# A change to a kernel

A Trainium2 kernel in Tile for eight cores. Each change is traced through the code before it is run; then its result is given, and at the end why.

## The inputs

From the reference program:

~~~python
D_MODEL = 1024
BATCH = 1
SEQ = 512
DEPTH = 1
HEAD_DIM = 64
NSA_HEADS = D_MODEL // 2 // HEAD_DIM
NSA_KV_GROUPS = 2
CMP_BLOCK = 32
CMP_STRIDE = 16
CMP_HIDDEN = 256
SEL_BLOCK = 64
SEL_TOPN = 16
NSA_WINDOW = 512
SWA_HEADS = D_MODEL // 2 // HEAD_DIM
SWA_KV_HEADS = 2
SWA_WINDOW = 128
REL_BUCKETS = 32
REL_MAX_DIST = 128
MEM_LEN = 256
XATTN_HEADS = 4
XATTN_HEAD_DIM = D_MODEL // XATTN_HEADS
D_FF = ((8 * D_MODEL // 3 + 127) // 128) * 128
NSA_WIDTH = NSA_HEADS * HEAD_DIM
NSA_KV_WIDTH = NSA_KV_GROUPS * HEAD_DIM
SWA_WIDTH = SWA_HEADS * HEAD_DIM
SWA_KV_WIDTH = SWA_KV_HEADS * HEAD_DIM
IN_WIDTH = NSA_WIDTH + 6 * NSA_KV_WIDTH + 3 * NSA_HEADS + SWA_WIDTH + 2 * SWA_KV_WIDTH + 2 * D_MODEL
Q_BLOCK = 128
EPS = 1e-6
NEG_INF = -1e30
FORCE = 1e4
kernel_name = 'hybrid_nsa_swa_sink_macaron_layer'
~~~

The reference program's inputs, by name, type and shape, before any split over the cores:

~~~text
x: bfloat16 [1, 512, 1024]
mem: bfloat16 [1, 256, 1024]
norm_ffn1: bfloat16 [1, 1024]
w1_gate: bfloat16 [1, 1024, 2816]
w1_up: bfloat16 [1, 1024, 2816]
w1_down: bfloat16 [1, 2816, 1024]
norm_mix: bfloat16 [1, 1024]
w_in: bfloat16 [1, 1024, 4120]
cmp_pe_k: bfloat16 [1, 32, 64]
cmp_w1_k: bfloat16 [1, 2048, 256]
cmp_w2_k: bfloat16 [1, 256, 64]
cmp_pe_v: bfloat16 [1, 32, 64]
cmp_w1_v: bfloat16 [1, 2048, 256]
cmp_w2_v: bfloat16 [1, 256, 64]
attn_sinks: bfloat16 [1, 8]
rel_bias: bfloat16 [32, 16]
w_up_a: bfloat16 [1, 512, 1024]
w_up_b: bfloat16 [1, 512, 1024]
w_out: bfloat16 [1, 1024, 1024]
norm_xattn: bfloat16 [1, 1024]
norm_mem: bfloat16 [1, 1024]
w_xq: bfloat16 [1, 1024, 1024]
w_xkv: bfloat16 [1, 1024, 2048]
w_xo: bfloat16 [1, 1024, 1024]
norm_ffn2: bfloat16 [1, 1024]
w2_gate: bfloat16 [1, 1024, 2816]
w2_up: bfloat16 [1, 1024, 2816]
w2_down: bfloat16 [1, 2816, 1024]
norm_final: bfloat16 [1024]
~~~

## The kernel

This version passes the check below. Parts that the changes do not touch are left out, as marked.

~~~python
import math
from contextlib import ExitStack
import numpy as np
import ml_dtypes
import concourse.bass as bass
from concourse import mybir
BF = mybir.dt.bfloat16
F32 = mybir.dt.float32
H = mybir.dt.float16
ACT = mybir.ActivationFunctionType
ALU = mybir.AluOpType
AX = mybir.AxisListType
GROUPS = [list(range(8))]
ALL = ("core_a", "core_b", "hbm")
D = 1024
EPS = 1e-6
NEG = -1e30
TABW = 1024
# ... lines 19 to 38 left out
def _tables():
    bf = ml_dtypes.bfloat16
    one = np.zeros((8, 33, 2, TABW), np.float32)
# ... lines 42 to 49 left out
    sel = np.zeros((128, 3, 2, 4), np.float32)
# ... lines 51 to 54 left out
        for half in range(2):
            tok = 8 * (half * 32 + rows % 32) + c
            cv[c, :, half] = tok >= 31
    rep = np.zeros((128, 2, 128), np.float32)
    for half in range(2):
        rep[half * 32 + rows % 32, half, rows] = 1.0
    cst = np.concatenate([np.eye(128), np.kron(np.eye(4), np.eye(32)[::-1]), rep.reshape(128, 256), sel.reshape(128, 24)], axis=1)
    return one.reshape(8, 33, 2 * TABW).astype(bf), cst.astype(bf), cv.astype(bf)
def kernel(tc, ins, outs, dbg=None):
    nc = tc.nc
    V, A, PE, G, SP = nc.vector, nc.scalar, nc.tensor, nc.gpsimd, nc.sync
    one_np, cst_np, cv_np = _tables()
    cst_d = nc.inline_tensor(cst_np, name="c_pack")
# ... lines 68 to 72 left out
    with ExitStack() as es:
        es.enter_context(tc.manual_schedule())
        sb = es.enter_context(tc.sbuf_pool(name="sb", bufs=1))
        wk = es.enter_context(tc.sbuf_pool(name="wk", bufs=2))
        dr = es.enter_context(tc.tile_pool(name="dr", bufs=1, space=bass.MemoryType.DRAM))
        pp = es.enter_context(tc.psum_pool(name="pp", bufs=6))
        pt = es.enter_context(tc.psum_pool(name="pt", bufs=2))
        def S(name, shape, dt=BF, tag=None, bufs=1):
            return sb.tile(shape, dt, name=name, tag=tag or name, bufs=bufs)
        def PS(shape, dt=F32):
            return pp.tile(shape, dt, name="ps", tag="ps")
        def PT(shape, dt=BF):
            return pt.tile(shape, dt, name="pst", tag="pst")
        def preload(f):
            A.preload_act_table(f)
        def fmaj(k):
            return W[k].rearrange("(k p) n -> p k n", p=128)
        x = ins["x"][0]
        xall = S("xall", [128, 4, D], tag="xall")
        xt = [xall[:, t, :] for t in range(4)]
        xv = x.rearrange("(p t) d -> p t d", t=4)
# ... lines 94 to 104 stand in the diff
            G.dma_start(out=rows[8 * n:8 * n + 8, :], in_=src.rearrange("(k p) -> k p", p=128))
        for n, k in enumerate(["cmp_pe_k", "cmp_pe_v"]):
            G.dma_start(out=rows[40 + 2 * n:42 + 2 * n, :], in_=W[k].rearrange("(m q) d -> m (q d)", q=2))
        relaug = S("relaug", [33, 16])
        V.memset(relaug[:], 1.0)
        G.dma_start(out=relaug[0:32, :], in_=ins["rel_bias"][:, :])
        sink_bf = S("sinkbf", [128, 2])
        sk = ins["attn_sinks"][0]
        with nc.allow_non_contiguous_dma(reason="tiny"):
            for h in range(4):
                G.dma_start(out=sink_bf[32 * h:32 * h + 32, :], in_=bass.AP(sk.tensor, h, [[0, 32], [4, 2]]))
# ... lines 116 to 127 left out
        onehot = S("onehot", [33, 2 * TABW], tag="ka")
# ... lines 129 to 131 left out
        SP.dma_start(out=xo_own[:], in_=x.rearrange("(i s) d -> s i d", s=8)[bass.ds(pid, 1)].squeeze(0))
        cval = S("cval", [128, 2])
        SP.dma_start(out=cval[:], in_=cv_d[bass.ds(pid, 1), :, :].squeeze(0))
        mema = S("mema", [128, 2, D], tag="xall")
        memt = [mema[:, t, :] for t in range(2)]
        SP.dma_start(out=mema[:], in_=ins["mem"][0].rearrange("(t p) d -> p t d", p=128))
# ... lines 138 to 144 left out
        SP.dma_start(out=wAB[:, :, 512:1280], in_=win[:, :, 512:1280])
        SP.dma_start(out=wC[:, :, 536:792], in_=win[:, :, 1816:2072])
# ... lines 147 to 149 left out
        def fence(ap):
            SP.dma_start(out=(fence_d if ap.dtype == BF else fence_h)[0:1, 8 * nf[0]:8 * nf[0] + 8], in_=ap)
            nf[0] += 1
        ones = S("ones", [128, 128])
        V.memset(ones[:], 1.0)
        epst = S("epst", [128, 1], F32)
        V.memset(epst[:], EPS)
        idh = S("idh", [128, 128], H)
        id32 = S("id32", [128, 128])
        g1F = S("g1F", [128, 8], F32)
        gF = S("gF", [128, 40], F32)
        gT = S("gT", [128, 44])
# ... lines 162 to 171 stand in the diff
            ss = S(f"ss{n}", [128, len(tiles)], F32)
            for t, xx in enumerate(tiles):
                junk = S(f"jk{n}{t}", [128, D], tag=f"jk{t % 2}")
                if t % 2 == 0:
                    A.activation(junk[:], xx, ACT.Square, accum_out=ss[:, t:t + 1])
                else:
                    V.scalar_tensor_tensor(junk[:], xx, 1.0, xx, ALU.mult, ALU.mult, accum_out=ss[:, t:t + 1])
            return ss
        def rdiag(ss, n, nt):
            rt = S(f"rt{n}", [128, nt], F32)
            A.activation(rt[:], ss[:], ACT.Sqrt, bias=epst[:], scale=1.0 / D)
            rr = S(f"rr{n}", [128, nt], F32)
            V.reciprocal(rr[:], rt[:])
            dg = [wk.tile([128, 128], H, name=f"dg{t}", tag=f"dg{t}", bufs=1) for t in range(nt)]
            for t in range(nt):
                V.tensor_scalar(dg[t][:], ident, rr[:, t:t + 1], None, ALU.mult)
            return dg
        def tmul(tiles, dg, n, dst, ncols):
            for ft in range(8):
                ps = PS([128, ncols])
                for t in range(len(tiles)):
                    PE.matmul(ps[:, 128 * t:128 * t + 128], tiles[t][:, 128 * ft:128 * ft + 128], dg[t][:], start=True, stop=True)
                if ft % 2:
                    A.activation(dst[:, ft, :], ps[:], ACT.Copy, scale=gcol(n)[:, ft:ft + 1])
                else:
                    V.tensor_scalar(dst[:, ft, :], ps[:], gcol(n)[:, ft:ft + 1], None, ALU.mult)
        hT = S("hT", [128, 8, 512], H, tag="hT")
        ss0 = sumsq(xt, 0)
        gps1 = PT([128, 8])
        PE.transpose(gps1[:], rows1[:], ident[0:8, 0:8])
        warm(8)
        dg0 = rdiag(ss0, 0, 4)
        V.tensor_copy(g1F[:], gps1[:])
# ... lines 205 to 216 stand in the diff
                                      start=(k == 0), stop=(k == 7))
                return pg
            def silu(pg, ms):
                for m in ms:
                    z = sizes[m]
# ... lines 222 to 233 stand in the diff
            with tc.collective(replica_groups=GROUPS, shared_outs=[rvt[:]], sems=2) as cc:
                incs = []
                for p in range(2):
                    pss = [PS([128, 512]) for _ in range(4)]
                    for k in ((0, 1), (2,)):
                        for f4 in range(4):
                            ft = 4 * p + f4
                            for kk in k:
                                PE.matmul(pss[f4][:], wd[:sizes[kk], kk, 128 * ft:128 * ft + 128], act[:sizes[kk], kk, :],
                                          start=(kk == 0), stop=(kk == 2))
                    for f4 in range(4):
                        src = tv(pss[f4][:])
                        if f4 % 2 == 0:
                            A.copy(sv(part[p][:, :, f4, :]), src)
                        else:
                            V.tensor_copy(sv(part[p][:, :, f4, :]), src)
                    incs.append(cc.remote_dma_broadcast_einops(
                        recv[p], part[p][:].rearrange("p s f i -> p s (f i)"),
                        remote_sem=cc.sems[p], rearrange="R p S f -> S p R f"))
                for p in range(2):
                    cc.wait_inc(cc.sems[p], incs[p], acquire=[recv[p]])
            return recv
        tab = S("tab", [8, 2, TABW], tag="va")
        tabd = dr.tile([8, 2, TABW], BF, name="tabd")
        NK = [256, 512]
# ... lines 259 to 265 stand in the diff
            V.tensor_scalar(id32[:], ident, FS, None, ALU.mult)
            V.tensor_copy(gT[:], gps[:])
            V.tensor_copy(gF[:], gps[:, 0:40])
            V.tensor_copy(kcS[:, :, :, 62], gT[:, 40:44].rearrange("p (j m) -> p j m", j=2))
# ... lines 270 to 296 stand in the diff
        psm = PS([128, 256])
        for k in range(8):
            PE.matmul(psm[:], wkv[:, k, 0, :], memT[:, k, :], start=(k == 0), stop=(k == 7))
        A.copy(kvo[:, 0:256], psm[:])
        psm2 = PS([128, 2, 128])
        for t in range(2):
# ... lines 303 to 318 stand in the diff
            rt = wk.tile([128, 64], F32, name="frt", tag="frt")
            A.activation(rt[:], ps[:], ACT.Sqrt, bias=epst[:], scale=1.0 / D)
            if nxt is not None:
                preload(nxt)
            rr = wk.tile([128, 64], F32, name="frr", tag="frr")
            V.reciprocal(rr[:], rt[:])
            for p in range(2):
# ... lines 326 to 346 stand in the diff
            for k in range(8):
                PE.matmul(psk[:, j, :], wt[:, k, c0:c0 + 128], h2[:, k, :], start=(k == 0), stop=(k == 7))
        kown = S("kown", [128, 320], H)
        V.tensor_copy(kown[:], psk[:].rearrange("p j i -> p (j i)"))
        psv = PS([64, 384])
        for j, (wt, c0) in enumerate([(wAB, 896), (wAB, 1152), (wC, 664)]):
            for k in range(8):
                PE.matmul(psv[:, 128 * j:128 * j + 128], h2[:, k, :], wt[:, k, c0:c0 + 128], start=(k == 0), stop=(k == 7))
        vown = S("vown", [64, 384], H)
        V.tensor_copy(vown[:], psv[:])
        ka = S("ka", [128, 8, 320], H)
        va = S("va", [128, 4, 384], H)
        with tc.collective(replica_groups=GROUPS, shared_outs=[ka[:], va[:]], sems=2) as cc:
            i0 = cc.remote_dma_broadcast_einops(ka[:], kown[:], remote_sem=cc.sems[0], repeat="R p f -> S p R f")
            i1 = cc.remote_dma_broadcast_einops(va[:], vown[:], remote_sem=cc.sems[1], repeat="R (a i) c -> S (i R) a c", sizes={"i": 16, "a": 4})
            cc.wait_inc(cc.sems[0], i0, acquire=[ka[:]])
            cc.wait_inc(cc.sems[1], i1, acquire=[va[:]])
        def qproj(nm, wt, c0):
            psq = PS([128, 4, 64])
            for m in range(4):
                for g in range(2):
                    for k in range(8):
                        PE.matmul(psq[64 * g:64 * g + 64, m, :], wt[:, k, c0 + 256 * g + 64 * m:c0 + 256 * g + 64 * m + 64],
                                  h2[:, k, :], start=(k == 0), stop=(k == 7))
            q = S(nm, [128, 2, 4, 32], H)
            V.tensor_scalar(q[:], psq[:].rearrange("p m (a i) -> p a m i", a=2), 0.125, None, ALU.mult)
            return q
        qb = qproj("qb", wC, 24)
        psg = PS([64, 24])
        for k in range(8):
            PE.matmul(psg[:], h2[:, k, :], wC[:, k, 0:24], start=(k == 0), stop=(k == 7))
# ... lines 378 to 401 stand in the diff
                         in_=W["w_in"][:, 2072 + D * j:2072 + D * j + D].rearrange("(k p) (c n) -> c p k n", p=128, c=8)[bass.ds(pid, 1)].squeeze(0))
        late = []
        def pace(dst, src, probe):
            SP.dma_start(out=dst, in_=src)
            late.append(probe)
            if len(late) >= 2:
                fence(late[-2])
        wup = S("wup", [128, 2, 4, D], tag="r1")
        for j, k in ((1, "w_up_b"), (0, "w_up_a")):
            pace(wup[:, j], fmaj(k), wup[0:1, j, 0:1, 0:8])
        wout = S("wout", [128, 8, D], tag="w1")
        wxq = S("wxq", [128, 8, D])
        wxo = S("wxo", [128, 8, D])
        for wt, k in ((wout, "w_out"), (wxq, "w_xq"), (wxo, "w_xo")):
            for hh in range(2):
# ... lines 417 to 422 stand in the diff
        vc = S("vc", [31, 2, 64], H)
        NMT = S("nmt", [128, 4, 4], F32)
        DEN = S("dent", [128, 4, 4], F32)
        SCT = S("sct", [128, 4, 4], F32)
        def kview(g, j, k0, n):
            return ka[64 * g:64 * g + 64, :, 64 * j + k0 // 8:64 * j + (k0 + n) // 8].rearrange("p r i -> p i r")
        def stage1(u):
            br, half, g = u
            hg = 2 * half + g
            if br == 3:
                q, n, kmov = qb, NK[half] - KB0[half], kview(g, 4, KB0[half], NK[half] - KB0[half])
                bi = bias[1][g][:, 512 - n:512]
            elif br == 0:
                n = 15 if half == 0 else 31
                q, kmov = qa, kcT[64 * g:64 * g + 64, :n]
                b0 = 512 - NK[half] + 31
                bi = bias[0][g][:, b0:b0 + 16 * (n - 1) + 1:16]
            else:
                n = NK[half]
                q, kmov = qa, kview(g, 1 + br, 0, n)
                bi = bias[0][g][:, 512 - n:512]
            ps = PS([128, 512])
            PE.matmul(ps[:, :n], idrev, bi, start=True, stop=False)
            PE.matmul(ps[:, :n], q[64 * g:64 * g + 64, half].rearrange("p m i -> p (m i)"), kmov, start=False, stop=True)
            nm = NMT[:, hg, br:br + 1]
            V.tensor_reduce(nm, ps[:, :n], AX.X, ALU.max, negate=True)
            if br == 3:
# ... lines 450 to 459 stand in the diff
            w = min(n, 128)
            tp = PT([128, 4, 128], H)
# ... lines 462 to 468 stand in the diff
            return pT, nb
        def stage3(u, pT, nb, oo):
            br, half, g = u
            for b in range(nb):
                if br == 0:
                    n = 15 if half == 0 else 31
                    PE.matmul(oo, pT[:n, b, :], vc[:n, g, :], start=True, stop=True, skip_group_check=True)
                else:
                    kb, c0 = {1: (0, 0), 2: (0, 128), 3: (KB0[half] // 128, 256)}[br]
                    PE.matmul(oo, pT[:, b, :], va[:, kb + b, c0 + 64 * g:c0 + 64 * g + 64], start=(b == 0), stop=(b == nb - 1),
                              skip_group_check=True)
        def finish(o16, half, g, oT):
            for par in range(2):
                PE.matmul(oT[64 * par:64 * par + 64, 2 * g:2 * g + 2, 32 * half:32 * half + 32], o16[:],
                          idh[:].rearrange("p (a b i) -> p b a i", a=2, b=2)[:, par], start=True, stop=True, skip_group_check=True)
        ooB = PS([128, 4, 64])
        ooA = [PS([128, 2, 3, 64]) for _ in range(2)]
        pipe = []
        def push(u, done):
            pipe.append([u, done, stage1(u)])
            if len(pipe) >= 2:
                e = pipe[-2]
                e[2] = stage2(e[0], *e[2])
            if len(pipe) >= 3:
                e = pipe[-3]
                e[1](e[0], *e[2])
        def flush():
            e = pipe[-1]
            e[2] = stage2(e[0], *e[2])
            for e in pipe[-2:]:
                e[1](e[0], *e[2])
            pipe.clear()
        def doneB(u, pT, nb):
            br, half, g = u
            stage3(u, pT, nb, ooB[:, 2 * half + g, :])
# ... lines 504 to 512 stand in the diff
                    G.tensor_copy(kcS[64 * p:64 * p + 64, j, :, 31 * g:31 * g + 31],
                                  ka[64 * g:64 * g + 64, bass.ds((pidg % 2) * 4 + p, 2, 2), bass.ds(pidg // 2 + 64 * j, 31, 2)])
        cpart = S("cpart", [128, 4, 64], H)
        cB = S("cB", [128, 8, 256], H, tag="part1")
        hB = S("hB", [128, 8, 512], H, tag="hT")
# ... lines 518 to 525 stand in the diff
                    for m in range(2):
# ... lines 527 to 575 stand in the diff
                PE.matmul(psc[64 * g:64 * g + 64, :], cw2[:, 0, ht, :], hid[:, ht, g, :], start=(ht == 0), stop=(ht == 1))
        V.tensor_scalar(kcT[:], psc[:], 0.5, None, ALU.mult)
        psw = PS([31, 2, 64])
        for g in range(2):
# ... lines 580 to 632 stand in the diff
                PE.matmul(pss[64 * (hd % 2):64 * (hd % 2) + 64, hd // 2, :], qx[:, 2 * hd + k, :], mkv[:, 2 * hd + k, 0:256],
                          start=(k == 0), stop=(k == 1))
# ... lines 635 to 641 stand in the diff
            A.activation(px[:, j, :], pss[:, j, :], ACT.Exp, bias=xm[:, j:j + 1], accum_out=xden[:, j:j + 1])
        preload(ACT.Sqrt)
        for j in range(2):
            V.reciprocal(xr[:, j:j + 1], xden[:, j:j + 1])
# ... lines 646 to 652 stand in the diff
        for hd in range(4):
            for dt in range(2):
                for t in range(2):
                    PE.matmul(pso[:, 2 * hd + dt, :], mkv[:, 2 * hd + dt, 256 + 128 * t:256 + 128 * t + 128],
                              pxT[:, hd // 2, t, 64 * (hd % 2):64 * (hd % 2) + 64], start=(t == 0), stop=(t == 1))
        ox = S("ox", [128, 8, 64], H)
        V.tensor_copy(ox[:, 0:4, :], pso[:, 0:4, :])
        A.copy(ox[:, 4:8, :], pso[:, 4:8, :])
        ps = lin(wxo, 8, ox)
# ... lines 662 to 670 stand in the diff
            incs = [cc.remote_dma_broadcast_einops(hA[p], h4[:, 4 * p:4 * p + 4, :].rearrange("p f i -> p (f i)"),
# ... lines 672 to 693 stand in the diff
        ov = outs[0][0].rearrange("(i r) d -> i r d", r=8)
        with tc.collective(replica_groups=GROUPS, shared_outs=[ya[:]], sems=2) as cc:
            incs = [cc.remote_dma_broadcast_einops(ya[:, :, 512 * p:512 * p + 512], yt[:, 512 * p:512 * p + 512],
                                                   remote_sem=cc.sems[p], repeat="R p f -> S p R f") for p in range(2)]
            for p in range(2):
                cc.wait_inc(cc.sems[p], incs[p], acquire=[ya[:, :, 512 * p:512 * p + 512]])
        for p in range(2):
            (SP, A)[p].dma_start(out=ov[:, :, 512 * p:512 * p + 512], in_=ya[:, :, 512 * p:512 * p + 512])
        if dbg:
            for nme, t in dict(x1=x1, ka=ka, va=va, qa=qa, oTa=oTa, oTb=oTb, x2=x2, x3=x3, x4=x4, mkv=mkv,
                               kcT=kcT, vc=vc, gates=gates, ox=ox).items():
                dbg(nme, t)
~~~

## The check

Each version is built for the chip and then run in the instruction-level simulator with its race detector on. The run must end, and the outputs must be finite and agree with the reference within bounds. A version can fail by a data race, a semaphore race, a deadlock, NaN or inf, wrong values, a read of memory that it has not written, or a refusal by the build. The simulator fills memory that was never written with NaN and refuses most reads of bytes that still belong to an earlier tile. Tile gives a tile its slot at its first write; tiles of one tag take their slots in the order in which the code first writes them, while other ready work may be reordered; a deadlock over slots is found when the kernel is built. The race detector takes semaphore waits and drains, with what follows from them, as order. Queue order serves between TensorE's matmuls and transposes, except in the row-tile case below; on another engine it does not order a compute instruction's write after an earlier compute instruction's read, whatever the distance. It also counts as data races, when nothing orders them, two engines on one PSUM bank and 32-partition quadrant, reads included; two matmuls from different row tiles of one tiling mode into one bank and quadrant; and two Pool instructions in which different Q7 cores both read or both write the same 16 partitions, the cores being counted from each operand's start partition. A wait on an engine's compute instruction covers its earlier compute instructions. Most reads of SBUF or PSUM bytes last written under another tensor's name are refused, padding included.

## Change 1, to the kernel above

~~~diff
--- before.py
+++ after.py
@@ -94,11 +94,12 @@
         for t in range(4):
             SP.dma_start(out=xall[:, t, :], in_=xv[:, t, :])
         cst = S("cst", [128, 536])
-        A.dma_start(out=cst[:], in_=cst_d[:, :])
+        A.dma_start(out=cst[:, 0:128], in_=cst_d[:, 0:128])
         ident, idrev, rep, sel = cst[:, 0:128], cst[:, 128:256], cst[0:64, 256:512], cst[:, 512:536]
         rows1 = S("rows1", [8, 128])
         A.dma_start(out=rows1[:], in_=ins["norm_ffn1"][0].rearrange("(k p) -> k p", p=128))
         preload(ACT.Sqrt)
+        G.dma_start(out=cst[:, 128:536], in_=cst_d[:, 128:536])
         rows = S("rows", [44, 128])
         for n, k in enumerate(["norm_mem", "norm_mix", "norm_xattn", "norm_ffn2", "norm_final"]):
             src = ins[k] if k == "norm_final" else ins[k][0]
@@ -162,10 +163,12 @@
         sinkf = S("sinkf", [128, 2], F32)
         nsink = S("nsink", [128, 2], F32)
         kcS = S("kcS", [128, 2, 2, 64], H)
+        wbuf = S("wbuf", [128, 384])
+        V.memset(wbuf[:], 1.0)
         def warm(n):
             ps = PT([128, 512], F32)
             for _ in range(n):
-                PE.matmul(ps[:], ident, cst[:, 0:512], start=True, stop=True)
+                PE.matmul(ps[:, 0:384], ident, wbuf[:], start=True, stop=True)
         def gcol(n):
             return g1F[:] if n == 0 else gF[:, {3: 0, 1: 8, 2: 16, 4: 24, 5: 32}[n]:][:, 0:8]
         def sumsq(tiles, n):
@@ -205,12 +208,14 @@
         tmul(xt, dg0, 0, hT, 512)
         preload(ACT.Silu)
         sizes = [128, 128, 96]
-        def ffn(i, wg, wu, wd, mov, tv, sv, mid=None):
+        def ffn(i, wg, wu, wd, mov, tv, sv, mid=None, after=None):
             act = S(f"act{i}", [128, 3, 512], H, tag="act")
             pgs = []
-            def gate_up(ms):
+            def gate_up(ms, hooks=()):
                 pg = {(m, j): PS([128, 512]) for m in ms for j in range(2)}
                 for k in range(8):
+                    if 3 <= k < 3 + len(hooks):
+                        hooks[k - 3]()
                     for m in ms:
                         for j, wt in enumerate((wg, wu)):
                             PE.matmul(pg[m, j][:sizes[m], :], wt[:, k, 128 * m:128 * m + sizes[m]], mov(k),
@@ -222,12 +227,13 @@
                     sg = wk.tile([128, 512], H, name="sg", tag="sg")
                     A.activation(sg[:z], pg[m, 0][:z, :], ACT.Silu)
                     V.scalar_tensor_tensor(act[:z, m, :], pg[m, 1][:z, :], 0.5 / FS, sg[:z], ALU.mult, ALU.mult)
-            pg = gate_up((0, 1))
+            pg = gate_up((0, 1), mid or ())
             silu(pg, (0, 1))
             pg = gate_up((2,))
-            if mid is not None:
-                mid()
             silu(pg, (2,))
+            preload(ACT.Sqrt)
+            if after is not None:
+                after()
             part = [S(f"part{i}_{p}", [128, 8, 4, 64], H, tag=f"part{p}") for p in range(2)]
             rvt = S(f"recv{i}", [128, 2, 8, 256], H, tag="rv")
             recv = [rvt[:, p] for p in range(2)]
@@ -259,7 +265,7 @@
         KB0 = [0, 128]
         bias = [[S(f"bias{w}{g}", [128, 512]) for g in range(2)] for w in range(2)]
         ss3 = []
-        def mid1():
+        def mid_consts():
             gps = PT([128, 44])
             PE.transpose(gps[:], rows[:], ident[0:44, 0:44])
             V.tensor_copy(idh[:], ident)
@@ -270,27 +276,29 @@
             V.memset(kcS[:, :, :, 63], 0.0)
             V.tensor_copy(sinkf[:], sink_bf[:])
             V.tensor_scalar(nsink[:], sinkf[:], -1.0, None, ALU.mult)
-            for w in range(2):
-                for hh in range(2):
-                    ps = PT([8, 512], F32)
-                    PE.matmul(ps[:], relaug[:, 8 * w:8 * w + 8],
-                              onehot[:, w * TABW + 512 * hh:w * TABW + 512 * hh + 512], start=True, stop=True)
-                    V.tensor_copy(tab[:, w, 512 * hh:512 * hh + 512], ps[:])
-            SP.dma_start(out=tabd[:], in_=tab[:])
-            ss3.append(sumsq(memt, 3))
+        def mid_tab(w, hh):
+            ps = PT([8, 512], F32)
+            PE.matmul(ps[:], relaug[:, 8 * w:8 * w + 8],
+                      onehot[:, w * TABW + 512 * hh:w * TABW + 512 * hh + 512], start=True, stop=True)
+            V.tensor_copy(tab[:, w, 512 * hh:512 * hh + 512], ps[:])
+            if w == 1 and hh == 1:
+                SP.dma_start(out=tabd[:], in_=tab[:])
+                tap = tabd[:]
+                for ww in (1, 0):
+                    for g in range(2):
+                        for hd in range(4):
+                            off = tap.offset + (4 * g + hd) * 2 * TABW + ww * TABW
+                            SP.dma_start(out=bias[ww][g][32 * hd:32 * hd + 32, :], in_=bass.AP(tap.tensor, off, [[8, 32], [1, 512]]))
+                ss3.append(sumsq(memt, 3))
+        mids = [mid_consts] + [lambda w=w, hh=hh: mid_tab(w, hh) for w in range(2) for hh in range(2)]
+        def after1():
+            ss3.append(rdiag(ss3[0], 3, 2))
         recv1 = ffn(1, w1g, w1u, w1d, lambda k: hT[:, k, :],
-                    lambda a: a.rearrange("p (t i b) -> p b t i", t=4, b=2), lambda a: a.rearrange("p (b t) i -> p b t i", b=2), mid1)
-        preload(ACT.Sqrt)
+                    lambda a: a.rearrange("p (t i b) -> p b t i", t=4, b=2), lambda a: a.rearrange("p (b t) i -> p b t i", b=2), mids, after1)
+        fence(recv1[1][0:1, 7, 0:8])
         SP.dma_start(out=wC[:, :, 0:536], in_=win[:, :, 1280:1816])
-        tap = tabd[:]
-        for w in (1, 0):
-            for g in range(2):
-                for hd in range(4):
-                    off = tap.offset + (4 * g + hd) * 2 * TABW + w * TABW
-                    SP.dma_start(out=bias[w][g][32 * hd:32 * hd + 32, :], in_=bass.AP(tap.tensor, off, [[8, 32], [1, 512]]))
-        fence(recv1[1][0:1, 7, 0:8])
         SP.dma_start(out=wAB[:, :, 0:512], in_=win[:, :, 0:512])
-        dg3 = rdiag(ss3[0], 3, 2)
+        dg3 = ss3[1]
         memT = S("memT", [128, 8, 256], H)
         tmul(memt, dg3, 3, memT, 256)
         kvo = S("kvo", [128, 512], H)
@@ -303,16 +311,18 @@
             for k in range(8):
                 PE.matmul(psm2[:, t, :], memT[:, k, 128 * t:128 * t + 128], wkv[:, k, 1, :], start=(k == 0), stop=(k == 7))
         A.copy(kvo[:, 256:512], psm2[:].rearrange("p t n -> p (t n)"))
-        def fnorm(n, xs, dst, nxt):
+        def fnorm(n, xs, dst, nxt, w0=3):
             gc = gcol(n)
             sq = wk.tile([128, 8, 64], BF, name="sq", tag="sq", bufs=1)
             xg = wk.tile([128, 8, 64], F32, name="xg", tag="xg", bufs=1)
             ps = PS([128, 64])
             for p in range(2):
                 sl = slice(4 * p, 4 * p + 4)
-                A.activation(sq[:, sl, :], xs[:, sl, :], ACT.Square)
-                V.tensor_tensor(xg[:, sl, :], xs[:, sl, :], gc[:, sl].unsqueeze(2).to_broadcast([128, 4, 64]), ALU.mult)
-            warm(3)
+                A.activation(sq[:, sl, :], xs[p], ACT.Square)
+            for p in (1, 0):
+                sl = slice(4 * p, 4 * p + 4)
+                V.tensor_tensor(xg[:, sl, :], xs[p], gc[:, sl].unsqueeze(2).to_broadcast([128, 4, 64]), ALU.mult)
+            warm(w0)
             for k in range(8):
                 PE.matmul(ps[:], ones[:], sq[:, k, :], start=(k == 0), stop=(k == 7))
             warm(4)
@@ -326,21 +336,28 @@
                 V.tensor_tensor(dst[:, 4 * p:4 * p + 4, :], xg[:, 4 * p:4 * p + 4, :],
                                 rr[:].unsqueeze(1).to_broadcast([128, 4, 64]), ALU.mult)
         def rsum(recv, first=None):
-            ps = PS([128, 8, 64])
-            if first is not None:
-                for ft in range(8):
-                    PE.matmul(ps[:, ft, :], first[:, 128 * ft:128 * ft + 128], ident[0:64, 0:64],
-                              start=(ft == 0), stop=False, skip_group_check=True)
+            out = []
+            for p in range(2):
+                ps = PS([128, 4, 64])
+                if first is not None:
+                    for f4 in range(4):
+                        ft = 4 * p + f4
+                        PE.matmul(ps[:, f4, :], first[:, 128 * ft:128 * ft + 128], ident[0:64, 0:64],
+                                  start=(f4 == 0), stop=False, skip_group_check=True)
+                out.append(ps)
             for p in range(2):
                 for r in range(8):
-                    PE.matmul(ps[:, 4 * p:4 * p + 4, :].rearrange("p f i -> p (f i)"), id32[:], recv[p][:, r, :],
-                              start=(first is None and r == 0 and p == 0), stop=(r == 7), skip_group_check=True)
-            return ps
+                    PE.matmul(out[p][:].rearrange("p f i -> p (f i)"), id32[:], recv[p][:, r, :],
+                              start=(first is None and r == 0), stop=(r == 7), skip_group_check=True)
+            return out
+        def halves(t):
+            return [t[:, 0:4, :], t[:, 4:8, :]]
         ps1 = rsum(recv1, xo_own)
         h2 = S("h2", [128, 8, 64], H, tag="hh", bufs=2)
-        fnorm(1, ps1[:], h2, ACT.Exp)
+        fnorm(1, [ps1[0][:], ps1[1][:]], h2, ACT.Exp, w0=0)
         x1 = S("x1", [128, 8, 64], F32, tag="xr", bufs=2)
-        A.copy(x1[:], ps1[:])
+        for p in range(2):
+            A.copy(x1[:, 4 * p:4 * p + 4, :], ps1[p][:])
         cols = [(wAB, 512), (wAB, 640), (wAB, 768), (wAB, 1024), (wC, 536)]
         psk = PS([128, 5, 64])
         for j, (wt, c0) in enumerate(cols):
@@ -378,24 +395,12 @@
         gth = S("gth", [64, 24], H)
         A.activation(gth[:], psg[:], ACT.Tanh, scale=0.5)
         qa = qproj("qa", wAB, 0)
-        gt = PS([128, 2, 24])
-        for half in range(2):
-            PE.matmul(gt[:, half, :], rep[:, 128 * half:128 * half + 128], gth[:], start=True, stop=True)
-        gsel = S("gsel", [128, 2, 24], F32)
-        for half in range(2):
-            V.scalar_tensor_tensor(gsel[:, half, :], gt[:, half, :], 1.0, sel, ALU.add, ALU.mult)
-        graw = S("graw", [128, 2, 6], F32)
-        V.tensor_reduce(graw[:], gsel[:].rearrange("p a (b h) -> p a b h", h=4), AX.X, ALU.add)
-        gates = S("gates", [128, 2, 3, 2], F32)
-        V.tensor_scalar(gates[:], graw[:].rearrange("p a (b g) -> p a b g", g=2), 0.5, None, ALU.mult)
-        for half in range(2):
-            V.tensor_scalar(gates[:, half, 0, :], gates[:, half, 0, :], cval[:, half:half + 1], None, ALU.mult)
-        fence(ka[0:1, 7, 0:8])
-        cw1 = S("cw1", [128, 2, 2, 256])
+        cw1 = S("cw1", [128, 2, 2, 256], tag="memT")
         cw2 = S("cw2", [128, 2, 2, 64])
         for j, k in enumerate("kv"):
             SP.dma_start(out=cw1[:, j], in_=W[f"cmp_w1_{k}"].rearrange("(m p) n -> p m n", p=128))
             SP.dma_start(out=cw2[:, j], in_=W[f"cmp_w2_{k}"].rearrange("(m p) n -> p m n", p=128))
+        fence(ka[0:1, 7, 0:8])
         wGs = S("wGs", [128, 8, 2, 128])
         for j in range(2):
             SP.dma_start(out=wGs[:, :, j, :],
@@ -417,6 +422,14 @@
                 pace(wt[:, 4 * hh:4 * hh + 4, :], fmaj(k)[:, 4 * hh:4 * hh + 4, :], wt[0:1, 4 * hh:4 * hh + 1, 0:8])
         w2g, w2u, w2d = ffn_w(2, "w2")
         ffn_load(2, w2g, w2u, w2d)
+        def lin(wt, kk, src, order=None):
+            out = [PS([128, 4, 64]) for _ in range(2)]
+            for k0 in range(0, kk, 4):
+                for m in range(8):
+                    for k in range(k0, k0 + 4):
+                        PE.matmul(out[m // 4][:, m % 4, :], wt[:, k, 128 * m:128 * m + 128], src[:, k, :],
+                                  start=(k == 0 and m % 4 == 0), stop=(k == kk - 1), skip_group_check=True)
+            return out
         oTa = S("oTa", [128, 4, 64], H)
         oTb = S("oTb", [128, 4, 64], H)
         kcT = S("kcT", [128, 31], H)
@@ -450,10 +463,6 @@
                 V.tensor_tensor(nm, nm, nsink[:, g:g + 1], ALU.min)
             P = wk.tile([128, 512], H, name="P", tag="P", bufs=3)
             A.activation(P[:, :n], ps[:, :n], ACT.Exp, bias=nm, accum_out=DEN[:, hg, br:br + 1])
-            if br == 3:
-                es_ = wk.tile([128, 1], F32, name="es", tag="es", bufs=4)
-                A.activation(es_[:], sinkf[:, g:g + 1], ACT.Exp, bias=nm)
-                V.tensor_tensor(DEN[:, hg, 3:4], DEN[:, hg, 3:4], es_[:], ALU.add)
             return P, n
         def stage2(u, P, n):
             nb = (n + 127) // 128
@@ -462,7 +471,7 @@
             for b in range(nb):
                 PE.transpose(tp[:w, b, :], P[:, 128 * b:128 * b + w], idh[:])
             pT = wk.tile([128, 4, 128], H, name="pT", tag="pT", bufs=3)
-            if u[0] == 1:
+            if u[0] == 3:
                 A.copy(pT[:w, :nb, :], tp[:w, :nb, :])
             else:
                 V.tensor_copy(pT[:w, :nb, :], tp[:w, :nb, :])
@@ -504,9 +513,6 @@
         def doneA(u, pT, nb):
             br, half, g = u
             stage3(u, pT, nb, ooA[half][:, g, br, :])
-        for half in range(2):
-            for g in range(2):
-                push((3, half, g), doneB)
         for j in range(2):
             for g in range(2):
                 for p in range(2):
@@ -518,8 +524,9 @@
         mkv = S("mkv", [128, 8, 512], H, tag="rv")
         gsh = S("gsh", [128, 8, 128], H, tag="act")
         gall = S("gall", [128, 8, 128], H, tag="part0")
+        push((3, 0, 0), doneB)
+        push((3, 0, 1), doneB)
         with tc.collective(replica_groups=GROUPS, shared_outs=[cB[:], hB[:], mkv[:]], sems=3) as cc:
-            i1 = cc.remote_dma_broadcast_einops(hB[:], h2[:].rearrange("p f i -> p (f i)"), remote_sem=cc.sems[1], repeat="R p f -> S p R f")
             psp = PS([128, 4, 64])
             for j in range(2):
                 for ht in range(2):
@@ -527,49 +534,59 @@
                         PE.matmul(psp[:, 2 * j + ht, :], cw1[:, j, m, 128 * ht:128 * ht + 128], kcS[:, j, m, :], start=(m == 0), stop=(m == 1))
             V.tensor_copy(cpart[:], psp[:])
             i0 = cc.remote_dma_broadcast_einops(cB[:], cpart[:].rearrange("p a n -> p (a n)"), remote_sem=cc.sems[0], repeat="R p f -> S p R f")
+            i1 = cc.remote_dma_broadcast_einops(hB[:], h2[:].rearrange("p f i -> p (f i)"), remote_sem=cc.sems[1], repeat="R p f -> S p R f")
             i2 = cc.remote_dma_broadcast_einops(mkv[:], kvo[:], remote_sem=cc.sems[2], repeat="R p f -> S p R f")
+            cc.wait_inc(cc.sems[0], i0, acquire=[cB[:]])
             cc.wait_inc(cc.sems[1], i1, acquire=[hB[:]])
-            cc.wait_inc(cc.sems[0], i0, acquire=[cB[:]])
+            push((3, 1, 0), doneB)
+            push((3, 1, 1), doneB)
+            push((1, 0, 0), doneA)
+            push((1, 0, 1), doneA)
+            es_in = S("es_in", [128, 2, 2], F32)
+            V.tensor_tensor(es_in[:], NMT[:, :, 3].rearrange("p (a g) -> p a g", a=2), sinkf[:].unsqueeze(1).to_broadcast([128, 2, 2]), ALU.add)
+            es_o = S("es_o", [128, 4], F32)
+            A.activation(es_o[:], es_in[:].rearrange("p a g -> p (a g)"), ACT.Exp)
+            push((1, 1, 0), doneA)
+            V.tensor_tensor(SCT[:, :, 3], DEN[:, :, 3], es_o[:], ALU.add)
+            V.reciprocal(SCT[:, :, 3], SCT[:, :, 3])
+            o16s = [wk.tile([128, 64], H, name="o16", tag="o16", bufs=4) for _ in range(4)]
+            for hg in range(4):
+                V.tensor_scalar(o16s[hg][:], ooB[:, hg, :], SCT[:, hg, 3:4], None, ALU.mult)
+            push((1, 1, 1), doneA)
+            oTBp = PS([128, 4, 64])
+            for half in range(2):
+                for g in range(2):
+                    finish(o16s[2 * half + g], half, g, oTBp)
+            V.tensor_copy(oTb[:], oTBp[:])
+            psh = PS([128, 4, 64])
+            for r in range(8):
+                PE.matmul(psh[:].rearrange("p a n -> p (a n)"), idh[:], cB[:, r, :], start=(r == 0), stop=(r == 7))
+            pbias = S("pbias", [128, 4], F32)
+            V.tensor_copy(pbias[:], psh[:, :, 62])
+            hx = S("hx", [128, 4, 62], F32, tag="jk0")
+            V.tensor_tensor(hx[:], psh[:, :, 0:62], pbias[:].unsqueeze(2).to_broadcast([128, 4, 62]), ALU.add)
+            hu = S("hu", [128, 4, 62], F32, tag="jk1")
+            V.tensor_tensor(hu[:], hx[:], hx[:], ALU.mult)
+            V.tensor_scalar(hu[:], hu[:], 0.044715, 1.0, ALU.mult, ALU.add)
+            V.tensor_tensor(hu[:], hu[:], hx[:], ALU.mult)
+            hth = S("hth", [128, 4, 62], F32)
+            A.activation(hth[:], hu[:], ACT.Tanh, scale=math.sqrt(2.0 / math.pi))
+            def gate_half(j):
+                psx = PS([128, 8, 64])
+                for k in range(8):
+                    PE.matmul(psx[:], wGs[:, k, j, :], hB[:, :, 64 * k:64 * k + 64], start=(k == 0), stop=(k == 7))
+                A.activation(gsh[:, :, 64 * j:64 * j + 64], psx[:], ACT.Tanh, scale=0.5)
+            push((2, 0, 0), doneA)
+            gate_half(1)
+            push((2, 0, 1), doneA)
             cc.wait_inc(cc.sems[2], i2, acquire=[mkv[:]])
-        for half in range(2):
-            for g in range(2):
-                push((1, half, g), doneA)
-        V.reciprocal(SCT[:, :, 3], DEN[:, :, 3])
-        oTBp = PS([128, 4, 64])
-        for half in range(2):
-            for g in range(2):
-                hg = 2 * half + g
-                o16 = wk.tile([128, 64], H, name="o16", tag="o16")
-                V.tensor_scalar(o16[:], ooB[:, hg, :], SCT[:, hg, 3:4], None, ALU.mult)
-                finish(o16, half, g, oTBp)
-        V.tensor_copy(oTb[:], oTBp[:])
-        for j in range(2):
-            psx = PS([128, 8, 64])
-            for k in range(8):
-                PE.matmul(psx[:], wGs[:, k, j, :], hB[:, :, 64 * k:64 * k + 64], start=(k == 0), stop=(k == 7))
-            A.activation(gsh[:, :, 64 * j:64 * j + 64], psx[:], ACT.Tanh, scale=0.5)
+        hid = S("hid", [128, 4, 2, 31], H)
+        V.scalar_tensor_tensor(hid[:].rearrange("p a g n -> p (a g n)"), hth[:].rearrange("p a n -> p (a n)"), 1.0,
+                               hx[:].rearrange("p a n -> p (a n)"), ALU.add, ALU.mult)
+        gate_half(0)
         with tc.collective(replica_groups=GROUPS, shared_outs=[gall[:]], sems=1) as cc:
             i0 = cc.remote_dma_broadcast_einops(gall[:], gsh[:], remote_sem=cc.sems[0], rearrange="R p S f -> S p R f")
             cc.wait_inc(cc.sems[0], i0, acquire=[gall[:]])
-        for half in range(2):
-            for g in range(2):
-                push((2, half, g), doneA)
-        psh = PS([128, 4, 64])
-        for r in range(8):
-            PE.matmul(psh[:].rearrange("p a n -> p (a n)"), idh[:], cB[:, r, :], start=(r == 0), stop=(r == 7))
-        pbias = S("pbias", [128, 4], F32)
-        V.tensor_copy(pbias[:], psh[:, :, 62])
-        hx = S("hx", [128, 4, 62], F32, tag="jk0")
-        V.tensor_tensor(hx[:], psh[:, :, 0:62], pbias[:].unsqueeze(2).to_broadcast([128, 4, 62]), ALU.add)
-        hu = S("hu", [128, 4, 62], F32, tag="jk1")
-        G.tensor_tensor(hu[:], hx[:], hx[:], ALU.mult)
-        G.tensor_scalar(hu[:], hu[:], 0.044715, 1.0, ALU.mult, ALU.add)
-        G.tensor_tensor(hu[:], hu[:], hx[:], ALU.mult)
-        hth = S("hth", [128, 4, 62], F32)
-        A.activation(hth[:], hu[:], ACT.Tanh, scale=math.sqrt(2.0 / math.pi))
-        hid = S("hid", [128, 4, 2, 31], H)
-        V.scalar_tensor_tensor(hid[:].rearrange("p a g n -> p (a g n)"), hth[:].rearrange("p a n -> p (a n)"), 1.0,
-                               hx[:].rearrange("p a n -> p (a n)"), ALU.add, ALU.mult)
         psc = PS([128, 31])
         for g in range(2):
             for ht in range(2):
@@ -580,53 +597,90 @@
             for ht in range(2):
                 PE.matmul(psw[:, g, :], hid[:, 2 + ht, g, :], cw2[:, 1, ht, :], start=(ht == 0), stop=(ht == 1))
         V.tensor_scalar(vc[:], psw[:], 0.5, None, ALU.mult)
-        def lin(wt, kk, src):
-            ps = PS([128, 8, 64])
-            for m in range(8):
-                for k in range(kk):
-                    PE.matmul(ps[:, m, :], wt[:, k, 128 * m:128 * m + 128], src[:, k, :], start=(k == 0), stop=(k == kk - 1))
-            return ps
-        for half in range(2):
+        gt = PS([128, 2, 24])
+        for half in range(2):
+            PE.matmul(gt[:, half, :], rep[:, 128 * half:128 * half + 128], gth[:], start=True, stop=True)
+        gsel = S("gsel", [128, 2, 24], F32)
+        for half in range(2):
+            V.scalar_tensor_tensor(gsel[:, half, :], gt[:, half, :], 1.0, sel, ALU.add, ALU.mult)
+        graw = S("graw", [128, 2, 6], F32)
+        V.tensor_reduce(graw[:], gsel[:].rearrange("p a (b h) -> p a b h", h=4), AX.X, ALU.add)
+        gates = S("gates", [128, 2, 3, 2], F32)
+        V.tensor_scalar(gates[:], graw[:].rearrange("p a (b g) -> p a b g", g=2), 0.5, None, ALU.mult)
+        for half in range(2):
+            V.tensor_scalar(gates[:, half, 0, :], gates[:, half, 0, :], cval[:, half:half + 1], None, ALU.mult)
+        psC = PS([128, 4, 31])
+        for half in range(2):
+            n = 15 if half == 0 else 31
+            b0 = 512 - NK[half] + 31
             for g in range(2):
-                push((0, half, g), doneA)
-        flush()
+                hg = 2 * half + g
+                PE.matmul(psC[:, hg, :n], idrev, bias[0][g][:, b0:b0 + 16 * (n - 1) + 1:16], start=True, stop=False, skip_group_check=True)
+                PE.matmul(psC[:, hg, :n], qa[64 * g:64 * g + 64, half].rearrange("p m i -> p (m i)"), kcT[64 * g:64 * g + 64, :n],
+                          start=False, stop=True, skip_group_check=True)
+        for half in range(2):
+            n = 15 if half == 0 else 31
+            V.tensor_reduce(NMT[:, 2 * half:2 * half + 2, 0], psC[:, 2 * half:2 * half + 2, :n], AX.X, ALU.max, negate=True)
+        PC = wk.tile([128, 4, 32], H, name="PC", tag="PC", bufs=1)
+        for half in range(2):
+            n = 15 if half == 0 else 31
+            for g in range(2):
+                hg = 2 * half + g
+                A.activation(PC[:, hg, :n], psC[:, hg, :n], ACT.Exp, bias=NMT[:, hg, 0:1], accum_out=DEN[:, hg, 0:1])
+        push((2, 1, 0), doneA)
+        tpC = PT([128, 4, 128], H)
+        pTC = wk.tile([32, 4, 128], H, name="pTC", tag="pTC", bufs=1)
+        for half in range(2):
+            n = 15 if half == 0 else 31
+            for g in range(2):
+                PE.transpose(tpC[:n, 2 * half + g, :], PC[:, 2 * half + g, :n], idh[:])
+            V.tensor_copy(pTC[:n, 2 * half:2 * half + 2, :], tpC[:n, 2 * half:2 * half + 2, :])
+        push((2, 1, 1), doneA)
+        psb = lin(wup[:, 1], 4, oTb)
+        for half in range(2):
+            n = 15 if half == 0 else 31
+            for g in range(2):
+                PE.matmul(ooA[half][:, g, 0, :], pTC[:n, 2 * half + g, :], vc[:n, g, :], start=True, stop=True, skip_group_check=True)
         mg = [S(f"mg{j}", [128, 8, 64], H) for j in range(2)]
-        psb = lin(wup[:, 1], 4, oTb)
-        oTAp = PS([128, 4, 64])
         V.reciprocal(SCT[:, :, 0:3], DEN[:, :, 0:3])
         for half in range(2):
             V.tensor_tensor(SCT[:, 2 * half:2 * half + 2, 0:3], SCT[:, 2 * half:2 * half + 2, 0:3],
                             gates[:, half].rearrange("p b g -> p g b"), ALU.mult)
-        for half in range(2):
-            for g in range(2):
-                hg = 2 * half + g
-                t1 = wk.tile([128, 64], F32, name="t1", tag="t1")
-                A.activation(t1[:], ooA[half][:, g, 0, :], ACT.Copy, scale=SCT[:, hg, 0:1])
-                t2 = wk.tile([128, 64], F32, name="t2", tag="t2")
-                V.scalar_tensor_tensor(t2[:], ooA[half][:, g, 1, :], SCT[:, hg, 1:2], t1[:], ALU.mult, ALU.add)
-                o16 = wk.tile([128, 64], H, name="o16", tag="o16")
-                V.scalar_tensor_tensor(o16[:], ooA[half][:, g, 2, :], SCT[:, hg, 2:3], t2[:], ALU.mult, ALU.add)
-                finish(o16, half, g, oTAp)
+        flush()
+        oTAp = PS([128, 4, 64])
+        t1s = [wk.tile([128, 64], F32, name="t1", tag="t1", bufs=4) for _ in range(4)]
+        t2s = [wk.tile([128, 64], F32, name="t2", tag="t2", bufs=4) for _ in range(4)]
+        order = [(h, g) for h in range(2) for g in range(2)]
+        for h, g in order:
+            V.tensor_scalar(t1s[2 * h + g][:], ooA[h][:, g, 0, :], SCT[:, 2 * h + g, 0:1], None, ALU.mult)
+        for h, g in order:
+            V.scalar_tensor_tensor(t2s[2 * h + g][:], ooA[h][:, g, 1, :], SCT[:, 2 * h + g, 1:2], t1s[2 * h + g][:], ALU.mult, ALU.add)
+        for p in range(2):
+            sl = slice(4 * p, 4 * p + 4)
+            V.scalar_tensor_tensor(mg[1][:, sl, :], gall[:, sl, 64:128], 1.0, psb[p][:], ALU.add, ALU.mult)
+        preload(ACT.Sqrt)
+        for h, g in order:
+            o16 = wk.tile([128, 64], H, name="o16", tag="o16", bufs=4)
+            V.scalar_tensor_tensor(o16[:], ooA[h][:, g, 2, :], SCT[:, 2 * h + g, 2:3], t2s[2 * h + g][:], ALU.mult, ALU.add)
+            finish(o16, h, g, oTAp)
         V.tensor_copy(oTa[:], oTAp[:])
-        V.scalar_tensor_tensor(mg[1][:], gall[:, :, 64:128], 1.0, psb[:], ALU.add, ALU.mult)
-        preload(ACT.Sqrt)
         psa = lin(wup[:, 0], 4, oTa)
         mrg = S("mrg", [128, 8, 64], H)
         for p in range(2):
             sl = slice(4 * p, 4 * p + 4)
-            V.scalar_tensor_tensor(mg[0][:, sl, :], gall[:, sl, 0:64], 1.0, psa[:, sl, :], ALU.add, ALU.mult)
+            V.scalar_tensor_tensor(mg[0][:, sl, :], gall[:, sl, 0:64], 1.0, psa[p][:], ALU.add, ALU.mult)
             V.tensor_tensor(mrg[:, sl, :], mg[0][:, sl, :], mg[1][:, sl, :], ALU.add)
         ps = lin(wout, 8, mrg)
         x2 = S("x2", [128, 8, 64], F32, tag="xr", bufs=2)
         for p in range(2):
             sl = slice(4 * p, 4 * p + 4)
-            V.scalar_tensor_tensor(x2[:, sl, :], ps[:, sl, :], 0.5, x1[:, sl, :], ALU.mult, ALU.add)
+            V.scalar_tensor_tensor(x2[:, sl, :], ps[p][:], 0.5, x1[:, sl, :], ALU.mult, ALU.add)
         h3 = S("h3", [128, 8, 64], H, tag="hh", bufs=2)
-        fnorm(2, x2[:], h3, ACT.Exp)
+        fnorm(2, halves(x2), h3, ACT.Exp)
         ps = lin(wxq, 8, h3)
-        qx = S("qx", [128, 8, 64], H)
-        V.tensor_scalar(qx[:, 0:4, :], ps[:, 0:4, :], 1.0 / 16, None, ALU.mult)
-        A.activation(qx[:, 4:8, :], ps[:, 4:8, :], ACT.Copy, scale=1.0 / 16)
+        qx = S("qx", [128, 8, 64], H, tag="mg0")
+        V.tensor_scalar(qx[:, 0:4, :], ps[0][:], 1.0 / 16, None, ALU.mult)
+        A.activation(qx[:, 4:8, :], ps[1][:], ACT.Copy, scale=1.0 / 16)
         pss = PS([128, 2, 256])
         for hd in range(4):
             for k in range(2):
@@ -635,7 +689,7 @@
         xm = S("xm", [128, 2], F32)
         xden = S("xden", [128, 2], F32)
         xr = S("xrcp", [128, 2], F32)
-        px = S("px", [128, 2, 256], H)
+        px = S("px", [128, 2, 256], H, tag="mg1")
         tp = PT([128, 2, 2, 128], H)
         for j in range(2):
             V.tensor_reduce(xm[:, j:j + 1], pss[:, j, :], AX.X, ALU.max, negate=True)
@@ -646,7 +700,7 @@
             V.tensor_scalar(px[:, j, :], px[:, j, :], xr[:, j:j + 1], None, ALU.mult)
             for t in range(2):
                 PE.transpose(tp[:, j, t, :], px[:, j, 128 * t:128 * t + 128], idh[:])
-        pxT = S("pxT", [128, 2, 2, 128], H)
+        pxT = S("pxT", [128, 2, 2, 128], H, tag="mrg")
         V.tensor_copy(pxT[:, 0], tp[:, 0])
         A.copy(pxT[:, 1], tp[:, 1])
         pso = PS([128, 8, 64])
@@ -662,9 +716,9 @@
         x3 = S("x3", [128, 8, 64], F32, tag="xr", bufs=2)
         for p in range(2):
             sl = slice(4 * p, 4 * p + 4)
-            V.tensor_tensor(x3[:, sl, :], ps[:, sl, :], x2[:, sl, :], ALU.add)
+            V.tensor_tensor(x3[:, sl, :], ps[p][:], x2[:, sl, :], ALU.add)
         h4 = S("h4", [128, 8, 64], H, tag="hh", bufs=2)
-        fnorm(4, x3[:], h4, ACT.Silu)
+        fnorm(4, halves(x3), h4, ACT.Silu)
         hAt = S("hA", [128, 2, 8, 256], H, tag="hT")
         hA = [hAt[:, p] for p in range(2)]
         with tc.collective(replica_groups=GROUPS, shared_outs=[hAt[:]], sems=2) as cc:
@@ -672,22 +726,21 @@
                                                    remote_sem=cc.sems[p], repeat="R p f -> S p R f") for p in range(2)]
             for p in range(2):
                 cc.wait_inc(cc.sems[p], incs[p], acquire=[hA[p]])
-        warm(10)
+        warm(7)
         recv2 = ffn(2, w2g, w2u, w2d, lambda k: hA[k // 4][:, :, 64 * (k % 4):64 * (k % 4) + 64],
                     lambda a: a.rearrange("p (s i) -> p s i", s=8), lambda a: a)
-        preload(ACT.Sqrt)
-        warm(12)
+        warm(6)
         ps2 = rsum(recv2)
         x4 = S("x4", [128, 8, 64], F32, tag="xr", bufs=2)
         for p in range(2):
             sl = slice(4 * p, 4 * p + 4)
-            V.tensor_tensor(x4[:, sl, :], ps2[:, sl, :], x3[:, sl, :], ALU.add)
+            V.tensor_tensor(x4[:, sl, :], ps2[p][:], x3[:, sl, :], ALU.add)
         y = S("y", [128, 8, 64], tag="hh", bufs=2)
-        fnorm(5, x4[:], y, None)
+        fnorm(5, halves(x4), y, None)
         yps = PT([64, D])
         for ft in range(8):
             PE.transpose(yps[:, 128 * ft:128 * ft + 128], y[:, ft, :], ident)
-        yt = S("yt", [64, D])
+        yt = S("yt", [64, D], tag="xown")
         V.tensor_copy(yt[:, 0:512], yps[:, 0:512])
         A.copy(yt[:, 512:1024], yps[:, 512:1024])
         ya = S("ya", [64, 8, D], tag="r1")
~~~

### Trace

1. Hunks in order.
- `cst` loads in two DMAs (A columns 0:128, G columns 128:536).
- New `wbuf` feeds `warm`.
- `ffn` takes hooks at k=3..7 and an `after` callback; `preload(ACT.Sqrt)` moves inside.
- `mid1` splits into five hooks, the last holding the `tabd` and bias DMAs; `rdiag` for mem moves to `after1`.
- `fnorm` takes two halves; `rsum` and `lin` return two banks each.
- `cw1` goes to tag memT; `gates` moves later; the sink term is batched in `es_in`/`es_o`.
- Pushes, the cmp hidden layer and `gate_half(1)` move inside the three-semaphore collective.
- Branch 0 becomes batched `psC`, `PC`, `tpC`, `pTC`.
- o16/t1/t2 get 4 buffers; qx, px, pxT, yt reuse tags; warm counts change.

2. Constants. Are all `cst` bytes written before use? 0:128 and 128:536 cover 536 columns. `ident` needs only the first; `idrev`, `rep`, `sel` read the second, within the same tile, so Tile orders them. `warm` now reads `ident` and `wbuf`, and `V.memset(wbuf[:], 1.0)` writes all 384 columns. It writes 384 fp32 of one bank, and nobody reads them. `warm(0)` names a PT tile that is never written, so it takes no slot. Closed.

3. Hooks. `3 <= k < 3 + len(hooks)` with five hooks calls indices 0..4 at k=3..7, all inside k<8. Four `pg` banks are open meanwhile; hooks use PT only, two other banks, so their start flags clear no bits of `pg`. First hook writes idh, id32, gT and gF; hooks 1..4 are (w,hh)=(0,0),(0,1),(1,0),(1,1), so `tab` is complete before `SP.dma_start(out=tabd[:], in_=tab[:])`. The lambdas bind w and hh by default arguments. `ss3[0]` is the sumsq from the last hook and `ss3[1]` the rdiag list from `after1`; `dg3 = ss3[1]` matches. Could sumsq(memt) block on `mema`, tag xall? Its slot frees after `tmul(xt, ...)`, which precedes ffn. The dg slots free there too. For ffn 2, `mid or ()` and `after=None` are harmless. Closed.

4. SP order. `fence(recv1...)` now precedes the wC load, and the cw1 loads precede `fence(ka...)`. cw1 has 2·2·256·2 = 2048 bytes in memT's 4096; its first write waits for the last memT read in psm2, PE work that needs nothing later on SP: wkv is not loaded in those moved lines. The number of fences is unchanged, so the `nf` offsets are too. No cycle.

5. `rsum`. For `first`, p=0: f4=0 has start and clears the bank over all four quadrants (M=128); f4=1..3 find bits clear and overwrite; eight id32 matmuls accumulate, the last with r=7. p=1 has its own bank. Without `first`, r=0 starts over all 256 columns. `lin`: m=0,k=0 starts bank 0, m=4,k=0 starts bank 1; m=1,k=0 overwrites on clear bits; the second k0=4 pass accumulates with no start. This is the idiom of one `first_mm` per bank that the Trainium skill's PSUM page gives. Values hold.

6. `fnorm` reads `xs[p]`: for ps1 A squares p=0,1 while V multiplies p=1,0. Same-bank pairs are ordered by Tile's bank tracking. The final loop uses `xg` in SBUF, and both halves are written. Every caller passes two [128,4,64] views. Closed.

7. Sink. Units 3 are u1..u4; `es_in` is emitted after u6, so NMT[:, :, 3] holds the four minimised values and DEN[:, :, 3] the four sums. es_in[a,g] = nm + sinkf[g], exp of it equals the former `bias=nm` form, and hg=2a+g matches the flattened es_o. SCT[:, :, 3] = 1/(DEN+es). ooB: u1 done at u3, u2 at u4, u3 at u5, u4 at u6; o16s are read after u7. Complete.

8. PS slots, six. Do they run out? ooB takes one at u3's push, ooA[0] at u7 (u5 done), ooB frees after o16s, then oTBp, psh in turn, and ooA[1] at u9 (u7 done). Around u12: ooA×2, u12's scores and psC, each freed by its exp, then psb×2: at most 6, with psC and scores not depending on psb. flush uses PT only; oTAp makes five with psb. psa needs two: psb frees at mg[1] and ooA at the o16 operations, all earlier. PT: tpC frees by its two copies before the next tp need. No slot deadlock.

9. Collective. `cB`, `hB` are acquired by wait_inc before psh and gate_half(1) read them; mkv is read only after its wait, much later. i0, i1, i2 each keep their own semaphore, so no increments meet. `cpart`, `h2` and `kvo` come from earlier work. kcS copies on G precede the cmp matmuls. gate_half(0) stands before the gather, so gsh is whole. No core needs a peer's later collective to pass this one.

10. `psC`. Four groups in one bank: idrev start, then qa rows 64g:64g+64. A start for hg=1 clears bits of hg=0, already finished; data stay. Is there a row-tile race? hg=0 uses rows 0..63 and hg=1 rows 64..127, one tiling mode, one bank, all quadrants. Between each such pair stands `PE.matmul(psC[:, hg, :n], idrev, ...)`, K=128, full rows: a different mode spanning both tiles. The stated race concerns different row tiles of one mode; q0 before idrev and idrev before q1 are each ordered by queue. The same holds for hg=1 to hg=2. The transitive reading closes it, though a pairwise detector would not; this is the weakest link.

11. Rest of branch 0. For n=15 and 31, the reductions read [128,2,n], all written; PC is written and read only to n. tpC is 4·128·2 = 1024 bytes. pTC[:n] is copied with the same n as the product with vc reads. ooA[half][:, g, 0, :] starts in a bank where br 1 (and for half 0, br 2) has finished; (2,1,g) is accumulated later, contiguous over b, starting itself. The PE-to-V alternation on tpC's bank is ordered by tracking. DEN columns 0..2 are complete before the reciprocal, u12's exp being emitted earlier.

12. Operands. hu moves from G to V on fp32 SBUF. mg and t2 operations have one PSUM tensor each. o16, t1, t2 have four slots for four live tiles. qx takes mg0 after mrg has read it; px takes mg1; pxT takes mrg after lin(wout). Each is 1024 bytes and fully written before reading. yt is fully written by two halves; the xown allocation is left out, and xo_own's last read is in rsum. Space: about +768 wbuf, +1280 PC/pTC, +1280 for extra buffers, against −2048 cw1, −3072 for three, so no growth.

13. Weighing. No certain fault was found. The riskiest access is psC's pair of row tiles in one bank, closed by the full-row idrev matmul between them; if that fails, a data race comes first. Work inside an open collective is second. The forecast is that the version passes.

Verdict before the run: it passes the check (chance of passing: 72 in 100).

### Result

The version failed with a data race.

~~~text
concourse.bass_interp.WorkerRaceCondition: Worker process crashed during simulation: 1 (exit code 1), 2 (exit code 1), 3 (exit code 1), 4 (exit code 1), 5 (exit code 1), 6 (exit code 1), 7 (exit code 1), 8 (exit code 1)
Worker 1 raised bass_rust.PsumBankConflict: PSUM bank conflict (core 0): PE WRITE(ps_1089) and the earlier PE WRITE(ps_1089) both use PSUM bank 4, partitions 0-31, and nothing orders them: the earlier instruction is PE instruction #1024 and engine PE is only synchronized with PE instructions through #1008. PSUM collision: two Tensor Engine matmuls from different row tiles (stationary operands at SBUF partitions 0 and 64, tiling mode 64x128) write the same PSUM bank quadrant (partitions 0-127 and 0-127) without ordering. The PE array runs different row tiles of one tiling mode concurrently; on  [cut]
Prior Instruction I-1091 :  PE Matmult out=[dt.float32@ps_1089_set:[[124, 128], [1, 15]]] in=[dt.float16@kcT_819_set:[[31, 64], [1, 15]], dt.float16@qa_779_set:[[256, 64], [1, 128]]] start_tensor_calc=False stop_tensor_calc=True tile_size=(64, 128) tile_position=(0, 0) ldweights=False  layer=timed_kernel
Current Instruction I-1093 :  PE Matmult out=[dt.float32@ps_1089_set+31:[[124, 128], [1, 15]]] in=[dt.float16@kcT_819_set+1984:[[31, 64], [1, 15]], dt.float16@qa_779_set+16384:[[256, 64], [1, 128]]] start_tensor_calc=False stop_tensor_calc=True tile_size=(64, 128) tile_position=(64, 0) ldweights=False  layer=timed_kernel
Prior Instruction Traceback:
File "kernel.py", line 619, in kernel
PE.matmul(psC[:, hg, :n], qa[64 * g:64 * g + 64, half].rearrange("p m i -> p (m i)"), kcT[64 * g:64 * g + 64, :n],
~~~

## Trying a fix

Step 10 already found this pair: I-1091 (tile position (0, 0)) and I-1093 ((64, 0)) both write ps_1089, which is `psC`, in bank 4 under mode 64x128; the full-row matmul between them supplies no order for the detector. A repair must give each `g` its own bank.

~~~diff
--- before.py
+++ after.py
@@ -610,5 +610,5 @@
         for half in range(2):
             V.tensor_scalar(gates[:, half, 0, :], gates[:, half, 0, :], cval[:, half:half + 1], None, ALU.mult)
-        psC = PS([128, 4, 31])
+        psC = [PS([128, 2, 31]) for _ in range(2)]
         for half in range(2):
             n = 15 if half == 0 else 31
@@ -616,10 +616,11 @@
             for g in range(2):
                 hg = 2 * half + g
-                PE.matmul(psC[:, hg, :n], idrev, bias[0][g][:, b0:b0 + 16 * (n - 1) + 1:16], start=True, stop=False, skip_group_check=True)
-                PE.matmul(psC[:, hg, :n], qa[64 * g:64 * g + 64, half].rearrange("p m i -> p (m i)"), kcT[64 * g:64 * g + 64, :n],
+                PE.matmul(psC[g][:, half, :n], idrev, bias[0][g][:, b0:b0 + 16 * (n - 1) + 1:16], start=True, stop=False, skip_group_check=True)
+                PE.matmul(psC[g][:, half, :n], qa[64 * g:64 * g + 64, half].rearrange("p m i -> p (m i)"), kcT[64 * g:64 * g + 64, :n],
                           start=False, stop=True, skip_group_check=True)
         for half in range(2):
             n = 15 if half == 0 else 31
-            V.tensor_reduce(NMT[:, 2 * half:2 * half + 2, 0], psC[:, 2 * half:2 * half + 2, :n], AX.X, ALU.max, negate=True)
+            for g in range(2):
+                V.tensor_reduce(NMT[:, 2 * half + g, 0:1], psC[g][:, half, :n], AX.X, ALU.max, negate=True)
         PC = wk.tile([128, 4, 32], H, name="PC", tag="PC", bufs=1)
         for half in range(2):
@@ -627,5 +628,5 @@
             for g in range(2):
                 hg = 2 * half + g
-                A.activation(PC[:, hg, :n], psC[:, hg, :n], ACT.Exp, bias=NMT[:, hg, 0:1], accum_out=DEN[:, hg, 0:1])
+                A.activation(PC[:, hg, :n], psC[g][:, half, :n], ACT.Exp, bias=NMT[:, hg, 0:1], accum_out=DEN[:, hg, 0:1])
         push((2, 1, 0), doneA)
         tpC = PT([128, 4, 128], H)
~~~

Each bank now receives 64-row matmuls from one row tile only, so the pair cannot meet. The second start in a bank follows a finished group and leaves its data. One more `ps` slot is held: two `ooA`, two `psC` and two score tiles make at most six, and the `psC` tiles are freed by exps emitted before the next push. A fault hidden later in the run, in the reused tags or the collectives, is the main risk. Chance of passing: 80 in 100.

The patched version passed the check.

The pass confirms that separate banks for `g` end the conflict and that six `ps` slots suffice; the patched version was not run on a chip. The patch cures the fault, at the cost of one more slot and four reductions instead of two. "A repair must give each `g` its own bank" is too strong: a semaphore wait or drain between the row tiles would also order them.

## Why change 1 failed

The deciding rule is in the check's text and the message: queue order does not serve across row tiles of one tiling mode, and the conflict is counted per bank and 32-partition quadrant, so disjoint columns do not help. Before the change, `stage1` gave each score unit its own `ps = PS([128, 512])`.

The Trainium skill's PSUM page reports that two row tiles of one mode in one bank and quadrant raised error 1004, or gave silently wrong sums at one or two columns. Whether the full-row matmul between them prevents that overlap on a chip was not tested.

The trace in hindsight. Step 10 found the exact pair and asked the right question, then closed it wrongly: "q0 before idrev and idrev before q1 are each ordered by queue. The same holds for hg=1 to hg=2. The transitive reading closes it". It assumed that a full-row matmul issued between two row tiles orders them. The check says only that queue order serves between TensorE's matmuls and transposes, "except in the row-tile case below", and counts as ordering semaphore waits and drains with what follows from them; nothing printed makes an intervening matmul either one. The step itself conceded that a pairwise detector would not accept the argument. Step 13 repeats the error where it calls the pair "closed by the full-row idrev matmul between them".

The code also showed the safe form: the old `stage1` calls `PS` for every unit, so g=0 and g=1 scores sat in different tiles, and two live tiles never share a bank.

Step 9 speaks of `cc.wait_inc` as a wait; by default the call only declares the count, and this core's later accesses to the `acquire=` buffers wait for it, so what the step concludes about the reads of `cB`, `hB` and `mkv` holds. That does not bear on this failure.

To carry over. When matmuls from different row tiles of one tiling mode, here 64-row stationary operands at partitions 0 and 64, would write one PSUM bank in the same 32-partition quadrant, give each row tile its own PSUM tile, keep their outputs in different quadrants, or show a semaphore wait or drain between them; a full-row matmul issued in between did not count as order for the detector.
